# A change to a kernel

A Trainium2 kernel in Tile for eight cores. Each change is traced through the code before it is run; then its result is given, and at the end why.

## The inputs

From the reference program:

~~~python
D_MODEL = 2048
BATCH = 1
SEQ = 256
DEPTH = 1
DEC_BATCH = 1
DEC_SEQ = 512
PAST_LEN = 128
H_A = 8
DK_A = 128
DV_A = 128
W_A = H_A * DV_A
CONV_DIM = 2 * H_A * DK_A + H_A * DV_A
KCONV = 5
CHUNK = 64
H_B = 8
Q_LORA = 1536
KV_LORA = 512
D_NOPE = 128
D_ROPE = 64
DV_B = 128
W_B = H_B * DV_B
Q_BLOCK = 128
ROPE_THETA = 10000.0
EPS = 1e-6
IN_SPLITS = (CONV_DIM, W_A, H_A, H_A, H_A, H_A, Q_LORA, KV_LORA, D_ROPE, W_B, D_MODEL, D_MODEL)
N_IN = sum(IN_SPLITS)
kernel_name = 'hybrid_gdn_mla_gated_encoder'
_drawn_inputs = setup_float32
def setup_float32(seed: int = 0) -> dict:
    key = jax.random.key(0)
    ks = jax.random.split(key, 24)
    nrm = lambda k, shape, fan: jax.random.normal(k, shape, jnp.float32) * (fan ** -0.5)
    gain = lambda k, shape: 1.0 + 0.02 * jax.random.normal(k, shape, jnp.float32)
    def dt_bias(k):
        dt = jnp.exp(jax.random.uniform(k, (DEPTH, H_A), jnp.float32) * (math.log(0.1) - math.log(0.001)) + math.log(0.001))
        return dt + jnp.log(-jnp.expm1(-dt))
    def a_log(k):
        return jnp.log(jax.random.uniform(k, (DEPTH, H_A), jnp.float32, 1.0, 16.0))
    return {
        'x_prompt': jax.random.normal(ks[0], (BATCH, SEQ, D_MODEL), jnp.float32),
        'x_sample': jax.random.normal(ks[1], (DEC_BATCH, DEC_SEQ, D_MODEL), jnp.float32),
        'norm_in': gain(ks[2], (DEPTH, D_MODEL)),
        'w_in': nrm(ks[3], (DEPTH, D_MODEL, N_IN), D_MODEL),
        'conv_w': nrm(ks[4], (DEPTH, KCONV, CONV_DIM), KCONV),
        'a_log_f': a_log(ks[5]),
        'dt_bias_f': dt_bias(ks[6]),
        'a_log_b': a_log(ks[7]),
        'dt_bias_b': dt_bias(ks[8]),
        'o_norm_a': gain(ks[9], (DEPTH, DV_A)),
        'q_a_norm': gain(ks[10], (DEPTH, Q_LORA)),
        'w_q_b': nrm(ks[11], (DEPTH, Q_LORA, H_B * (D_NOPE + D_ROPE)), Q_LORA),
        'kv_a_norm': gain(ks[12], (DEPTH, KV_LORA)),
        'w_kv_b': nrm(ks[13], (DEPTH, KV_LORA, H_B * (D_NOPE + DV_B)), KV_LORA),
        'w_pa': nrm(ks[14], (DEPTH, W_A, D_MODEL), W_A),
        'w_pb': nrm(ks[15], (DEPTH, W_B, D_MODEL), W_B),
        'w_out': nrm(ks[16], (DEPTH, D_MODEL, D_MODEL), D_MODEL),
        'norm_f': gain(ks[17], (D_MODEL,)),
    }
def setup_float32(seed=0):
    import zlib
    import numpy as np
    out = dict(_drawn_inputs(seed))
    spreads = {}
    factors = {'norm_in': 5.514, 'o_norm_a': 28.193, 'q_a_norm': 8.0, 'kv_a_norm': 8.0, 'norm_f': 7.974}
    for name, (base, spread) in spreads.items():
        noise = np.random.default_rng([zlib.crc32(name.encode()), seed]).standard_normal(out[name].shape)
        drawn = base * np.exp(spread * noise) if base else spread * noise
        out[name] = __import__('jax').numpy.asarray(drawn.astype(out[name].dtype))
    for name, factor in factors.items():
        out[name] = (out[name] * factor).astype(out[name].dtype)
    return out
def setup_inputs():
    return {k: jnp.asarray(v).astype(jnp.bfloat16) for k, v in setup_float32(0).items()}
~~~

## The kernel

This version passes the check below. Parts that the changes do not touch are left out, as marked.

~~~python
from contextlib import ExitStack
# ... lines 2 to 7 stand in the diff
ALU = mybir.AluOpType
AX = mybir.AxisListType.X
ET = mybir.EngineType
GROUP = [list(range(8))]
EPS = 1e-6
NT = 6
ALL = ("core_a", "core_b", "hbm")
SEGS = ((0, 256), (256, 512))
def input_shard_spec():
    return {
        "w_q_b": (None, None, ALL),
        "w_kv_b": (None, None, ALL),
# ... lines 20 to 28 left out
def _consts():
    i = np.arange(128)
    tri = np.stack([(i[:, None] <= i[None, :]), (i[:, None] >= i[None, :])]).astype(np.float32)
# ... lines 32 to 34 left out
        same = (j // (2 * b)) == (c // (2 * b))
# ... lines 36 to 38 left out
    pos = np.concatenate([np.arange(256), np.arange(512)]).astype(np.float32)
    inv = (10000.0 ** (-np.arange(0, 64, 2, dtype=np.float32) / 64)).astype(np.float32)
    ang = pos[:, None] * inv[None, :]
    cs = np.stack([np.cos(ang), np.sin(ang)]).astype(np.float32)
    cs = cs.reshape(2, 6, 128, 32).transpose(2, 0, 1, 3).copy()
    return tri, lv, cs
def kernel(tc, ins, outs):
    nc = tc.nc
    with ExitStack() as es:
        pid = nc.partition_id()
        R = es.enter_context(tc.sbuf_pool(name="R", bufs=1))
        C = es.enter_context(tc.sbuf_pool(name="c", bufs=1))
        W = es.enter_context(tc.sbuf_pool(name="wk", bufs=1))
        RO = es.enter_context(tc.sbuf_pool(name="rot", bufs=2))
        PS = es.enter_context(tc.psum_pool(name="ps", bufs=3))
        es.enter_context(tc.manual_schedule(engines={ET.PE, ET.Activation, ET.DVE, ET.SP}))
        _body(tc, nc, ins, outs, pid, R, C, W, RO, PS)
def _body(tc, nc, ins, outs, pid, R, C, W, RO, PS):
    bf = ml_dtypes.bfloat16
    tri_np, lv_np, cs_np = _consts()
    cb = np.concatenate([np.eye(128, dtype=np.float32), lv_np.transpose(2, 0, 1, 3).reshape(128, 14 * 128),
                         tri_np.transpose(1, 0, 2).reshape(128, 256),
                         (tri_np.transpose(1, 0, 2).reshape(128, 256) - 1) * 30000], axis=1)
    cb_d = nc.inline_tensor(cb.astype(bf))
    cf_d = nc.inline_tensor(np.concatenate([tri_np.transpose(1, 0, 2).reshape(128, 256), cs_np.reshape(128, 384)], axis=1).copy())
    w_in = ins["w_in"][0]
    V, S, G, T, SY = nc.vector, nc.scalar, nc.gpsimd, nc.tensor, nc.sync
# ... lines 66 to 71 stand in the diff
        xt = R.tile([128, 2048], BF, offset=off, name=f"x{t}")
# ... lines 73 to 83 stand in the diff
    mneg = cbt[:, 2176:2432].rearrange("p (d c) -> p d c", d=2)
    gin = C.tile([128, 16], F32, name="gin")
    def load_w(slot, off, cols=128):
        wt = R.tile([128, 16, cols], BF, offset=(24 + 4 * slot) * K, name=f"w{off}")
        SY.dma_start(out=wt[:], in_=w_in[:, bass.ds(pid * cols + off, cols)].rearrange("(k p) c -> p k c", p=128))
        return wt
    O_A, O_Q, O_R, O_GA, O_GB, O_MA, O_MB = 4096, 4128, 6176, 3072, 6240, 7264, 9312
    cw = C.tile([128, 3, 5], BF, name="cw")
    cwf = C.tile([128, 3, 5], F32, name="cwf")
    for s in range(3):
        SY.dma_start(out=cw[:, s, :], in_=ins["conv_w"][0][:, bass.ds(pid * 128 + s * 1024, 128)].rearrange("k c -> c k"))
    wk = load_w(0, 1024)
    wq_a = load_w(1, 0)
    w32 = C.tile([128, 16, 32], BF, name="w32")
    SY.dma_start(out=w32[:], in_=w_in[:, O_A:O_A + 32].rearrange("(k p) c -> p k c", p=128))
    wabr = C.tile([128, 16, 68], BF, name="wabr")
    SY.dma_start(out=wabr[:, :, 4:68], in_=w_in[:, O_R:O_R + 64].rearrange("(k p) c -> p k c", p=128))
    wv = load_w(2, 2048)
    wlat = load_w(3, O_Q, 256)
    SY.dma_start(out=cbt[:, 128:], in_=cb_d[:, 128:])
    cft = C.tile([128, 640], F32, name="cft")
    SY.dma_start(out=cft[:], in_=cf_d[:, :])
    tri = cft[:, 0:256].rearrange("p (d c) -> p d c", d=2)
    cs = cft[:, 256:640].rearrange("p (a t c) -> p a t c", a=2, t=NT)
    hp = C.tile([128, 4], F32, name="hp")
    hpb = C.tile([128, 4], BF, name="hpb")
    for n, k in enumerate(("a_log_f", "a_log_b", "dt_bias_f", "dt_bias_b")):
        SY.dma_start(out=hpb[:, n:n + 1], in_=ins[k].broadcast_to((128, 1)))
    onab = C.tile([128, 1], BF, name="onab")
    SY.dma_start(out=onab[:], in_=ins["o_norm_a"].rearrange("o p -> p o"))
    lgain = C.tile([128, 16], BF, name="lgain")
    SY.dma_start(out=lgain[:, 0:12], in_=ins["q_a_norm"].rearrange("o (k p) -> p (o k)", p=128))
# ... lines 116 to 123 stand in the diff
    raws = []
    for s in range(3):
        rw = [R.tile([128, n + 4], BF, offset=108 * K + s * 1600 + sg * 544, name=f"raw{s}{sg}") for sg, (_, n) in enumerate(SEGS)]
        for sg, (_, n) in enumerate(SEGS):
            G.memset(rw[sg][:, 0:2], 0.0)
            G.memset(rw[sg][:, n + 2:n + 4], 0.0)
        raws.append(rw)
# ... lines 131 to 150 stand in the diff
        for k2 in range(8):
            pt = psum("gd", [128, 2, 256], BF)
# ... lines 153 to 159 stand in the diff
                for kk in range(2):
                    k = 2 * k2 + kk
                    S.activation(out=xnT[sg][:, k, c0:c0 + 256], in_=pt[:, kk, :], func=AF.Copy, scale=gin[:, k:k + 1])
    def project(wt, evac, c0=0, segs=(0, 1)):
        for sg in segs:
            n = SEGS[sg][1]
            pp = psum("acc", [128, n])
            for k in range(16):
                T.matmul(pp[:], lhsT=wt[:, k, c0:c0 + 128], rhs=xnT[sg][:, k, :], start=(k == 0), stop=(k == 15))
                if k % 4 == 3:
                    if k == 15:
                        evac(pp, sg)
                    yield 4 * n / 1950.0
# ... lines 173 to 190 stand in the diff
        def ev(pp, sg):
            t0, n = SEGS[sg]
# ... lines 193 to 214 stand in the diff
    for t in range(NT):
        pp = psum("acc", [128, 68])
        xt = xnT[0][:, :, t * 128:(t + 1) * 128] if t < 2 else xnT[1][:, :, (t - 2) * 128:(t - 1) * 128]
        for k in range(16):
            T.matmul(pp[:], lhsT=xt[:, k, :], rhs=wabr[:, k, :], start=(k == 0), stop=(k == 15))
# ... lines 220 to 225 stand in the diff
    wkv = R.tile([128, 4, 256], BF, offset=85 * K, name="wkv")
    SY.dma_start(out=wkv[:], in_=ins["w_kv_b"][0].rearrange("(k p) c -> p k c", p=128))
    G.tensor_tensor(out=wq[:], in0=wq[:], in1=lgain[:, 0:12].unsqueeze(2).broadcast_to((128, 12, 192)), op=ALU.mult)
    G.tensor_tensor(out=wkv[:], in0=wkv[:], in1=lgain[:, 12:16].unsqueeze(2).broadcast_to((128, 4, 256)), op=ALU.mult)
    V.tensor_copy(out=hp[:], in_=hpb[:])
    ona = C.tile([128, 1], F32, name="ona")
    V.tensor_scalar(out=ona[:], in0=onab[:], scalar1=0.5, scalar2=None, op0=ALU.mult)
    LW = 2 * 768 + 24
    lat_t = {}
    sg_t = [W.tile([128, 768], BF, name=f"sg{i}") for i in range(2)]
    gm = [W.tile([128, 768], BF, name=f"gm{m}") for m in range(4)]
    tail = {}
    def allgather(dst, src, pat="R p f -> S p R f"):
        with tc.collective(replica_groups=GROUP, shared_outs=[dst], sems=1) as cc:
            (recv,) = cc.sems
            inc = cc.remote_dma_broadcast_einops(dst, src, remote_sem=recv, repeat=pat)
            cc.wait_inc(recv, inc, acquire=[dst])
    def f_lat():
        lsendf = R.tile([128, LW // 2], F32, offset=96 * K, name="lsend")
        lsend = lsendf[:].bitcast(BF)
        sqs = [RO.tile([128, 768], BF, name="sq") for m in range(2)]
        for m in range(2):
            def ev(pp, sg, m=m):
                t0, n = SEGS[sg]
                V.tensor_copy(out=lsend[:, m * 768 + t0:m * 768 + t0 + n], in_=pp[:])
                S.activation(out=sqs[m][:, t0:t0 + n], in_=pp[:], func=AF.Square)
            yield from project(wlat, ev, c0=m * 128)
        yield 0.5
        st = psum("acc", [128, NT, 2])
        for t in range(NT):
            for m in range(2):
                T.matmul(st[:, t, m:m + 1], lhsT=sqs[m][:, t * 128:(t + 1) * 128], rhs=ones[:, 0:1], start=True, stop=True)
        V.tensor_copy(out=lsendf[:, 768:LW // 2], in_=st[:].rearrange("p t m -> p (t m)"))
        latgf = R.tile([128, 8, LW // 2], F32, offset=56 * K, name="latg")
        allgather(latgf[:], lsendf[:])
        lat_t["f"] = latgf
        yield 0.4
    def f_gates():
        for i, wt in enumerate((wga, wgb)):
            def ev(pp, sg, i=i):
                t0, n = SEGS[sg]
                th = RO.tile([128, 512], BF, name="thg")
# ... lines 268 to 273 stand in the diff
            if m == 1:
                wgm.append(load_w(0, O_MA, 256))
            def ev(pp, sg, m=m):
                t0, n = SEGS[sg]
                S.activation(out=gm[m][:, t0:t0 + n], in_=pp[:], func=AF.Tanh, scale=0.5)
                V.tensor_scalar(out=gm[m][:, t0:t0 + n], in0=gm[m][:, t0:t0 + n], scalar1=0.5, scalar2=0.5, op0=ALU.mult, op1=ALU.add)
            yield from project(wgm[m // 2], ev, c0=(m % 2) * 128)
    def f_att():
        latgf = lat_t["f"]
        latg = latgf[:].rearrange("p r f -> p (r f)").bitcast(BF).rearrange("p (r f) -> p r f", r=8)
        lst = latgf[:, :, 768:LW // 2]
        lss = W.tile([128, 2, NT], F32, name="lss")
        l2 = W.tile([128, 2, 12], F32, name="l2")
        V.tensor_reduce(out=l2[:, 0, :], in_=lst[:, 0:6, :].rearrange("p r f -> p f r"), axis=AX, op=ALU.add)
        V.tensor_reduce(out=l2[:, 1, :], in_=lst[:, 6:8, :].rearrange("p r f -> p f r"), axis=AX, op=ALU.add)
        V.tensor_reduce(out=lss[:].rearrange("p a t -> p (a t)"), in_=l2[:].rearrange("p a (t m) -> p (a t) m", m=2), axis=AX, op=ALU.add)
# ... lines 290 to 296 stand in the diff
        kt = R.tile([128, NT, 256], BF, offset=90 * K, name="kt")
        vt = R.tile([128, NT, 128], BF, offset=93 * K, name="vt")
        G.memset(qt[:, :, 192:256], 0.0)
        G.memset(kt[:, :, 192:256], 0.0)
        qpe = R.tile([128, NT, 64], F32, offset=96768, name="qpe")
        for t in range(NT):
            pk = psum("acc", [128, 256])
            for j in range(4):
                T.matmul(pk[:], lhsT=lat(12 + j, t), rhs=wkv[:, j, :], start=(j == 0), stop=(j == 3))
            S.activation(out=kt[:, t, 0:128], in_=pk[:, 0:128], func=AF.Copy, scale=lrs[:, 1, t:t + 1])
            V.tensor_scalar(out=vt[:, t, :], in0=pk[:, 128:256], scalar1=lrs[:, 1, t:t + 1], scalar2=None, op0=ALU.mult)
            yield 0.55
            pq = psum("acc", [128, 192])
            for j in range(12):
                T.matmul(pq[:], lhsT=lat(j, t), rhs=wq[:, j, :], start=(j == 0), stop=(j == 11))
                if j == 5:
                    yield 0.6
            S.activation(out=qt[:, t, 0:128], in_=pq[:, 0:128], func=AF.Copy, scale=lrs[:, 0, t:t + 1])
            V.tensor_scalar(out=qpe[:, t, :], in0=pq[:, 128:192], scalar1=lrs[:, 0, t:t + 1], scalar2=None, op0=ALU.mult)
            yield 0.6
        for src, dst in ((abr[:, :, 4:68], kt), (qpe, qt)):
            t1, t2 = src[:, :, 0:32], src[:, :, 32:64]
            a = RO.tile([128, NT, 32], F32, name="ra", bufs=1)
            b = RO.tile([128, NT, 32], F32, name="rb", bufs=1)
            G.tensor_tensor(out=a[:], in0=t1, in1=cs[:, 0], op=ALU.mult)
            G.tensor_tensor(out=b[:], in0=t2, in1=cs[:, 1], op=ALU.mult)
# ... lines 323 to 329 left out
        for n, (nm, src, c0) in enumerate((("k", kt, 0), ("q", qt, 0), ("kp", kt, 128), ("qp", qt, 128))):
            pt = psum("acc", [128, 768], BF)
            for t in range(NT):
                T.transpose(pt[:, t * 128:(t + 1) * 128], src[:, t, c0:c0 + 128], ident)
            dst = R.tile([128, 768], BF, offset=96 * K + 1536 * n, name=f"T{nm}")
# ... lines 335 to 343 left out
        def scores(t):
# ... lines 345 to 347 left out
            pp = psum("acc", [128, nk * 128])
# ... lines 349 to 359 left out
        def ptrans(t):
            k0, nk, pb = st[t]
            pt = psum("acc", [128, nk * 128], BF)
# ... lines 363 to 406 left out
    def chain():
        yield from f_lat()
        yield from f_gates()
        yield from f_mix()
    filler = chain()
    fstate = [0.0]
    def fill(us):
        fstate[0] += us
        while fstate[0] > 0:
            c = next(filler, None)
            if c is None:
                fstate[0] = 0.0
                return
            fstate[0] -= c
# ... lines 421 to 427 stand in the diff
        V.tensor_scalar(out=xg[:, d, :], in0=abr[:, :, d], scalar1=hp[:, 2 + d:3 + d], scalar2=None, op0=ALU.add)
    nal = W.tile([128, 2], F32, name="nal")
    S.activation(out=nal[:], in_=hp[:, 0:2], func=AF.Exp)
    S.activation(out=sp[:], in_=xg[:], func=AF.Abs)
    S.activation(out=sp[:], in_=sp[:], func=AF.Exp, scale=-1.0)
    S.activation(out=sp[:], in_=sp[:], func=AF.Ln, bias=1.0)
    V.scalar_tensor_tensor(out=xg[:], in0=xg[:], scalar=0.0, in1=sp[:], op0=ALU.max, op1=ALU.add)
    g = W.tile([128, 2, NT], F32, name="g")
    for d in range(2):
        V.tensor_scalar(out=g[:, d, :], in0=xg[:, d, :], scalar1=nal[:, d:d + 1], scalar2=-1.0, op0=ALU.mult, op1=ALU.mult)
    ghb = W.tile([128, 2, NT], BF, name="ghb")
# ... lines 439 to 459 stand in the diff
    T.matmul(pc[:, 12:24], lhsT=onesf[:], rhs=g[:].rearrange("p d t -> p (d t)"), start=True, stop=True)
    gc = W.tile([128, 24], F32, name="gc")
    V.tensor_copy(out=gc[:], in_=pc[:])
    egc = W.tile([128, 24], F32, name="egc")
    S.activation(out=egc[:], in_=gc[:], func=AF.Exp)
# ... lines 465 to 478 stand in the diff
        AT[d] = R.tile([128, 6, 128], BF, offset=47 * K + 1536 * d, name=f"AT{d}")
        aT[d] = R.tile([128, 6, 128], BF, offset=50 * K + 1536 * d, name=f"aT{d}")
        ke[d] = R.tile([128, 6, 128], BF, offset=53 * K + 1536 * d, name=f"ke{d}")
        qe[d] = R.tile([128, 6, 128], BF, offset=123 * K + 1536 * d, name=f"qe{d}")
        kdec[d] = R.tile([128, 6, 128], BF, offset=126 * K + 1536 * d, name=f"kdec{d}")
        dif = RO.tile([128, 6, 128], F32, name="dif", bufs=1)
        er = RO.tile([128, 6, 128], BF, name="er", bufs=1)
        for h in range(2):
            th_ = RO.tile([128, 3, 128], BF, name="trh")
            tl_ = RO.tile([128, 3, 128], BF, name="trl")
            for u in range(3):
# ... lines 490 to 492 left out
            pr = psum("gd", [128, 3, 128])
            T.matmul(pr[:].rearrange("p u c -> p (u c)"), lhsT=ones[:], rhs=th_[:].rearrange("p u c -> p (u c)"), start=True, stop=False)
            T.matmul(pr[:].rearrange("p u c -> p (u c)"), lhsT=ones[:], rhs=tl_[:].rearrange("p u c -> p (u c)"), start=False, stop=True)
            for u in range(3):
                t = h * 3 + u
                V.scalar_tensor_tensor(out=dif[:, t, :], in0=pr[:, u, :], scalar=gc[:, d * 6 + t:d * 6 + t + 1], in1=mneg[:, d, :],
                                       op0=ALU.subtract, op1=ALU.add)
            S.activation(out=er[:, h * 3:h * 3 + 3, :], in_=pr[:], func=AF.Exp)
            fill(1.0)
        S.activation(out=E[d][:], in_=dif[:], func=AF.Exp)
        G.tensor_tensor(out=qe[d][:].rearrange("p t c -> p (t c)"), in0=er[:].rearrange("p t c -> p (t c)"), in1=qT[:], op=ALU.mult)
    for t0, n in ((0, 2), (2, 4)):
        pg = psum("gd", [128, n, 128])
        pq = psum("gd", [128, n, 128])
        for u in range(n):
            sl = slice((t0 + u) * 128, (t0 + u + 1) * 128)
            T.matmul(pg[:, u, :], lhsT=kT[:, sl], rhs=kT[:, sl], start=True, stop=True)
            T.matmul(pq[:, u, :], lhsT=kT[:, sl], rhs=qT[:, sl], start=True, stop=True)
        for d in range(2):
            for u in range(n):
                V.scalar_tensor_tensor(out=AT[d][:, t0 + u, :], in0=pg[:, u, :], scalar=beta[:, d, t0 + u:t0 + u + 1],
                                       in1=E[d][:, t0 + u, :], op0=ALU.mult, op1=ALU.mult)
            V.tensor_tensor(out=aT[d][:, t0:t0 + n, :], in0=pq[:], in1=E[d][:, t0:t0 + n, :], op=ALU.mult)
        fill(1.5)
    def masked(l, d, eng):
        bt = RO.tile([128, 6, 128], BF, name=f"bt{d}")
        eng.tensor_tensor(out=bt[:], in0=AT[d][:], in1=lv[:, l, d, :].unsqueeze(1).broadcast_to((128, 6, 128)), op=ALU.mult)
        return bt
    def half(ap, b, par):
        return ap.rearrange("p t (n two b) -> p t n two b", two=2, b=b)[:, :, :, par, :]
    U, Tm = {}, {}
    for d in range(2):
        bt = masked(0, d, V)
        U[d] = R.tile([128, 6, 128], BF, offset=114 * K + 1536 * d, name=f"U{d}")
        V.tensor_tensor(out=U[d][:], in0=ident.unsqueeze(1).broadcast_to((128, 6, 128)), in1=bt[:], op=ALU.subtract)
        pt = psum("gd", [128, 6, 128], BF)
        for u in range(6):
            T.transpose(pt[:, u, :], U[d][:, u, :], ident)
# ... lines 531 to 544 stand in the diff
            for u in range(6):
                T.matmul(px[:, u, :], lhsT=bts[l, d][:, u, :], rhs=half(Tm[d][:], b, ev)[:, u], start=True, stop=True)
            S.activation(out=half(X[d][:], b, ev), in_=px[:].rearrange("p t (n b) -> p t n b", b=b), func=AF.Copy)
        fill(1.0)
        for d in range(2):
            ev, od = (0, 1) if d == 0 else (1, 0)
            pu = psum("gd", [128, 6, 64])
            for u in range(6):
                T.matmul(pu[:, u, :], lhsT=X[d][:, u, :], rhs=half(U[d][:], b, od)[:, u], start=True, stop=True)
            if l < 6:
                pw = psum("gd", [128, 6, 64])
                for u in range(6):
# ... lines 557 to 568 stand in the diff
        nwT[d] = R.tile([128, 6, 128], BF, offset=120 * K + 1536 * d, name=f"nwT{d}")
        for h in range(2):
            pw = psum("gd", [128, 3, 128])
            for u in range(3):
                T.matmul(pw[:, u, :], lhsT=ke[d][:, h * 3 + u, :], rhs=U[d][:, h * 3 + u, :], start=True, stop=True)
# ... lines 574 to 595 stand in the diff
        for ci, sg, d, tiles in act:
            t = tiles[step]
            Sb = state.get(ci)
            pv = psum("gd", [128, 128])
            T.matmul(pv[:], lhsT=U[d][:, t, :], rhs=vtok[:, t, :], start=True, stop=Sb is None)
            if Sb is not None:
                T.matmul(pv[:], lhsT=nwT[d][:, t, :], rhs=Sb[:], start=False, stop=True)
            vn = RO.tile([128, 128], BF, name=f"vn{ci}")
            S.activation(out=vn[:], in_=pv[:], func=AF.Copy, scale=beta[:, d, t:t + 1])
            vns[ci] = vn
        fill(0.6)
        for ci, sg, d, tiles in act:
            t = tiles[step]
            td = d * 6 + t
            Sb = state.get(ci)
            if step + 1 < len(tiles):
                pS = psum("gd", [128, 128])
                T.matmul(pS[:], lhsT=kdec[d][:, t, :], rhs=vns[ci][:], start=True, stop=True)
                Sn = RO.tile([128, 128], BF, name=f"S{ci}")
                if Sb is None:
                    V.tensor_copy(out=Sn[:], in_=pS[:])
# ... lines 617 to 632 stand in the diff
    for nm in ("w_pb", "w_pa"):
        wp[nm] = R.tile([128, 8, 256], BF, offset=(114 + 4 * len(wp)) * K, name=nm)
        SY.dma_start(out=wp[nm][:], in_=ins[nm][0].rearrange("(k p) c -> p k c", p=128))
    wo = R.tile([128, 16, 256], BF, offset=122 * K, name="wo")
    SY.dma_start(out=wo[:], in_=ins["w_out"][0].rearrange("(k p) c -> p k c", p=128))
    gf = W.tile([128, 256], BF, name="gf")
    SY.dma_start(out=gf[:], in_=ins["norm_f"].rearrange("(o c) -> o c", o=1).broadcast_to((128, 256)))
    fill(1000.0)
    obg = tail["obg"]
    mb = R.tile([128, 2, 768], BF, offset=29 * K, name="mb")
    for m in range(2):
        for (t0, n) in SEGS:
            pp = psum("acc", [128, n])
            for k in range(8):
                T.matmul(pp[:], lhsT=wp["w_pb"][:, k, m * 128:(m + 1) * 128], rhs=obg[:, k, t0:t0 + n], start=(k == 0), stop=(k == 7))
            V.tensor_tensor(out=mb[:, m, t0:t0 + n], in0=pp[:], in1=gm[m][:, t0:t0 + n], op=ALU.mult)
# ... lines 649 to 658 stand in the diff
            ms = R.tile([128, 2, 256], BF, offset=26 * K + 1024 * i, name=f"ms{i}")
            for m in range(2):
                pp = psum("acc", [128, 256])
                for k in range(8):
                    T.matmul(pp[:], lhsT=wp["w_pa"][:, k, m * 128:(m + 1) * 128], rhs=oag[:, k, sl], start=(k == 0), stop=(k == 7))
                tm = R.tile([128, 256], F32, offset=(95 + m) * K, name=f"tm{i}{m}")
                V.tensor_tensor(out=tm[:], in0=pp[:], in1=gm[2 + m][:, sl], op=ALU.mult)
                V.tensor_tensor(out=ms[:, m, :], in0=tm[:], in1=mb[:, m, sl], op=ALU.add)
# ... lines 667 to 673 stand in the diff
                pp = psum("acc", [128, 256])
                for j in range(16):
                    c0 = (j % 2) * 256 + u * 128
                    T.matmul(pp[:], lhsT=mgs[i][:, j // 2, c0:c0 + 128], rhs=wo[:, j, :], start=(j == 0), stop=(j == 15))
                y = R.tile([128, 256], F32, offset=(93 + t % 2) * K, name=f"y{t}")
                V.tensor_tensor(out=y[:], in0=pp[:], in1=xr[:, t, :], op=ALU.add)
# ... lines 680 to 696 stand in the diff
~~~

## The check

Each version is built for the chip and then run in the instruction-level simulator with its race detector on. The run must end, and the outputs must be finite and agree with the reference within bounds. A version can fail by a data race, a semaphore race, a deadlock, NaN or inf, wrong values, a read of memory that it has not written, or a refusal by the build. The simulator fills memory that was never written with NaN and refuses most reads of bytes that still belong to an earlier tile. Tile gives a tile its slot at its first write; tiles of one tag take their slots in the order in which the code first writes them, while other ready work may be reordered; a deadlock over slots is found when the kernel is built.

## Change 1, to the kernel above

~~~diff
--- before.py
+++ after.py
@@ -2,6 +2,7 @@
 import ml_dtypes
 import numpy as np
 from concourse import bass, mybir
+from concourse.libnrt import PhysicalAddress, get_dma_mask_from_physical, logical_to_physical_core_id
 BF = mybir.dt.bfloat16
 F32 = mybir.dt.float32
 AF = mybir.ActivationFunctionType
@@ -66,6 +67,8 @@
     K = 1024
     def psum(tag, shape, dt=F32, bufs=3):
         return PS.tile(shape, dt, tag=tag, name=tag, bufs=bufs)
+    zer = C.tile([128, 512], BF, name="zer")
+    G.memset(zer[:], 0.0)
     xs = []
     for t in range(NT):
         off = 44 * K + t * 4 * K if t < 3 else 80 * K + 512 + (t - 3) * 4 * K
@@ -73,11 +76,12 @@
         src = ins["x_prompt"][0, t * 128:(t + 1) * 128, :] if t < 2 else ins["x_sample"][0, (t - 2) * 128:(t - 1) * 128, :]
         SY.dma_start(out=xt[:], in_=src)
         xs.append(xt)
-        if t == 1:
+        if t == 2:
+            ginb = C.tile([128, 16], BF, name="ginb")
+            SY.dma_start(out=ginb[:], in_=ins["norm_in"].rearrange("o (k p) -> p (o k)", p=128))
+        if t == 0:
             cbt = C.tile([128, 128 + 1792 + 512], BF, name="cbt")
             SY.dma_start(out=cbt[:, 0:128], in_=cb_d[:, 0:128])
-            ginb = C.tile([128, 16], BF, name="ginb")
-            SY.dma_start(out=ginb[:], in_=ins["norm_in"].rearrange("o (k p) -> p (o k)", p=128))
     ident = cbt[:, 0:128]
     lv = cbt[:, 128:1920].rearrange("p (l d c) -> p l d c", l=7, d=2)
     trib = cbt[:, 1920:2176].rearrange("p (d c) -> p d c", d=2)
@@ -116,8 +120,6 @@
     SY.dma_start(out=lgain[:, 12:16], in_=ins["kv_a_norm"].rearrange("o (k p) -> p (o k)", p=128))
     ones = C.tile([128, 128], BF, name="ones")
     G.memset(ones[:], 1.0)
-    zer = C.tile([128, 512], BF, name="zer")
-    G.memset(zer[:], 0.0)
     onesf = C.tile([128, 128], F32, name="onesf")
     G.memset(onesf[:], 1.0)
     pidg = nc.gpsimd.partition_id()
@@ -131,20 +133,30 @@
     xnT = [R.tile([128, 16, 256], BF, offset=0, name="xnTP"), R.tile([128, 16, 512], BF, offset=8 * K, name="xnTS")]
     ss = C.tile([128, NT], F32, name="ss")
     rs = C.tile([128, NT], F32, name="rs")
-    def rsqrt(out, in_, scale):
-        S.activation(out=out, in_=in_, func=AF.Ln, scale=scale, bias=EPS)
-        S.activation(out=out, in_=out, func=AF.Exp, scale=-0.5)
-    def stats(t):
-        junk = R.tile([128, 2048], BF, offset=(64 + 4 * (t % 2)) * K, name=f"junk{t}")
-        if t % 2 == 0:
-            S.activation(out=junk[:], in_=xs[t][:], func=AF.Square, accum_out=ss[:, t:t + 1])
+    mhalf = C.tile([128, 16], F32, name="mhalf")
+    G.memset(mhalf[:], -0.5)
+    def rsqrt(out, in_, bias):
+        if bias:
+            G.tensor_scalar(out=out, in0=in_, scalar1=bias, scalar2=1.0, op0=ALU.add, op1=ALU.mult)
+            in_ = out
+        n = int(np.prod(out.shape[1:]))
+        mh = mhalf[:, 0:n]
+        if len(out.shape) == 3:
+            mh = mh.rearrange("p (a b) -> p a b", a=out.shape[1])
+        G.tensor_tensor(out=out, in0=in_, in1=mh, op=ALU.pow)
+    R2048 = float(np.sqrt(2048.0))
+    def stats(t, eng):
+        junk = R.tile([128, 2048], BF, offset=(60 + 4 * (t % 3)) * K, name=f"junk{t}")
+        if eng == "S":
+            S.activation(out=junk[:], in_=xs[t][:], func=AF.Square, scale=1.0 / R2048, accum_out=ss[:, t:t + 1])
         else:
-            V.tensor_tensor_reduce(out=junk[:], in0=xs[t][:], in1=xs[t][:], scale=1.0, scalar=0.0,
+            V.tensor_tensor_reduce(out=junk[:], in0=xs[t][:], in1=xs[t][:], scale=1.0 / 2048, scalar=0.0,
                                    op0=ALU.mult, op1=ALU.add, accum_out=ss[:, t:t + 1])
-    def scale(t0):
-        rsqrt(rs[:, t0:t0 + 2], ss[:, t0:t0 + 2], 1.0 / 2048)
-        for t in (t0, t0 + 1):
+    def scale(t, eng):
+        if eng == "V":
             V.tensor_scalar(out=xs[t][:], in0=xs[t][:], scalar1=rs[:, t:t + 1], scalar2=None, op0=ALU.mult)
+        else:
+            G.tensor_scalar(out=xs[t][:], in0=xs[t][:], scalar1=rs[:, t:t + 1], scalar2=1.0, op0=ALU.mult, op1=ALU.mult)
     def transp(t0):
         sg = 0 if t0 == 0 else 1
         c0 = 0 if t0 < 4 else 256
@@ -153,7 +165,7 @@
             for kk in range(2):
                 for q in range(2):
                     T.transpose(pt[:, kk, q * 128:(q + 1) * 128], xs[t0 + q][:, (2 * k2 + kk) * 128:(2 * k2 + kk + 1) * 128], ident)
-            if k2 % 2 == 0:
+            if k2 in (0, 2, 4, 6, 7):
                 V.tensor_tensor(out=xnT[sg][:, 2 * k2:2 * k2 + 2, c0:c0 + 256], in0=pt[:],
                                 in1=gin[:, 2 * k2:2 * k2 + 2].unsqueeze(2).broadcast_to((128, 2, 256)), op=ALU.mult)
             else:
@@ -173,18 +185,26 @@
     def run(gen):
         for _ in gen:
             pass
-    stats(0)
-    stats(1)
+    warm = C.tile([128, 1], F32, name="warm")
+    S.activation(out=warm[:], in_=zer[:, 0:1], func=AF.Exp)
+    stats(0, "S")
+    stats(1, "V")
+    rsqrt(rs[:, 0:2], ss[:, 0:2], EPS)
+    stats(2, "S")
+    scale(0, "V")
+    scale(1, "V")
+    stats(3, "V")
+    rsqrt(rs[:, 2:4], ss[:, 2:4], EPS)
     V.tensor_copy(out=gin[:], in_=ginb[:])
-    scale(0)
-    stats(2)
-    stats(3)
+    stats(4, "S")
     transp(0)
-    scale(2)
-    stats(4)
-    stats(5)
+    scale(3, "G")
+    scale(2, "V")
+    stats(5, "S")
+    rsqrt(rs[:, 4:6], ss[:, 4:6], EPS)
     transp(2)
-    scale(4)
+    scale(5, "G")
+    scale(4, "V")
     chan = [W.tile([128, 768], BF, name=f"ch{s}") for s in range(3)]
     caccs = {}
     def ev_conv(s):
@@ -193,22 +213,24 @@
             raw = raws[s][sg]
             S.activation(out=raw[:, 2:n + 2], in_=pp[:], func=AF.Copy)
             if sg == 0:
-                caccs[s] = R.tile([128, 768], F32, offset=(102 + 3 * (s % 2)) * K, name=f"cacc{s}")
+                caccs[s] = R.tile([128, 768], F32, offset=(105 if s == 0 else 102) * K, name=f"cacc{s}")
             acc = caccs[s]
             V.tensor_scalar(out=acc[:, t0:t0 + n], in0=raw[:, 0:n], scalar1=cwf[:, s, 0:1], scalar2=None, op0=ALU.mult)
             for k in range(1, 5):
                 V.scalar_tensor_tensor(out=acc[:, t0:t0 + n], in0=raw[:, k:k + n], scalar=cwf[:, s, k:k + 1],
                                        in1=acc[:, t0:t0 + n], op0=ALU.mult, op1=ALU.add)
-            if sg == 1:
-                th = RO.tile([128, 768], BF, name="th", bufs=1)
-                S.activation(out=th[:], in_=acc[:], func=AF.Tanh, scale=0.5)
-                V.scalar_tensor_tensor(out=chan[s][:], in0=th[:], scalar=1.0, in1=acc[:], op0=ALU.add, op1=ALU.mult)
         return ev
+    def silu(s):
+        acc = caccs[s]
+        th = RO.tile([128, 768], BF, name="th", bufs=1)
+        S.activation(out=th[:], in_=acc[:], func=AF.Tanh, scale=0.5)
+        V.scalar_tensor_tensor(out=chan[s][:], in0=th[:], scalar=1.0, in1=acc[:], op0=ALU.add, op1=ALU.mult)
     V.tensor_copy(out=cwf[:], in_=cw[:])
     run(project(wk, ev_conv(1), segs=(0,)))
     transp(4)
     run(project(wk, ev_conv(1), segs=(1,)))
     run(project(wq_a, ev_conv(0)))
+    silu(1)
     G.tensor_copy(out=wabr[:, :, 0:4].rearrange("p k (f o) -> p k f o", o=1),
                   in_=w32[:].rearrange("p k (f h) -> p k f h", f=4)[:, :, :, bass.ds(pidg, 1)])
     abr = W.tile([128, NT, 68], F32, name="abr")
@@ -220,6 +242,7 @@
         S.activation(out=abr[:, t, :], in_=pp[:], func=AF.Copy)
     wga = load_w(0, O_GA)
     run(project(wv, ev_conv(2)))
+    silu(0)
     wgb = load_w(1, O_GB)
     wq = R.tile([128, 12, 192], BF, offset=80 * K + 512, name="wq")
     SY.dma_start(out=wq[:], in_=ins["w_q_b"][0].rearrange("(k p) c -> p k c", p=128))
@@ -268,6 +291,8 @@
                 S.activation(out=th[:, 0:n], in_=pp[:], func=AF.Tanh, scale=0.5)
                 V.scalar_tensor_tensor(out=sg_t[i][:, t0:t0 + n], in0=th[:, 0:n], scalar=1.0, in1=pp[:], op0=ALU.add, op1=ALU.mult)
             yield from project(wt, ev)
+            if i == 0:
+                V.tensor_scalar(out=sg_t[0][:], in0=sg_t[0][:], scalar1=ona[:], scalar2=None, op0=ALU.mult)
     def f_gm():
         wgm = [load_w(2, O_MB, 256)]
         for m in range(4):
@@ -290,7 +315,7 @@
         lrs = W.tile([128, 2, NT], F32, name="lrs")
         V.tensor_scalar(out=lss[:, 0, :], in0=lss[:, 0, :], scalar1=1.0 / 1536, scalar2=None, op0=ALU.mult)
         V.tensor_scalar(out=lss[:, 1, :], in0=lss[:, 1, :], scalar1=1.0 / 512, scalar2=None, op0=ALU.mult)
-        rsqrt(lrs[:], lss[:], 1.0)
+        rsqrt(lrs[:], lss[:], EPS)
         def lat(j, t):
             return latg[:, j // 2, (j % 2) * 768 + t * 128:(j % 2) * 768 + (t + 1) * 128]
         qt = R.tile([128, NT, 256], BF, offset=87 * K, name="qt")
@@ -421,7 +446,6 @@
     beta = W.tile([128, 2, NT], F32, name="beta")
     S.activation(out=beta[:], in_=abr[:, :, 2:4].rearrange("p t d -> p d t"), func=AF.Tanh, scale=0.5)
     V.tensor_scalar(out=beta[:], in0=beta[:], scalar1=0.5, scalar2=0.5, op0=ALU.mult, op1=ALU.add)
-    fill(4.0)
     xg = W.tile([128, 2, NT], F32, name="xg")
     sp = W.tile([128, 2, NT], F32, name="sp")
     for d in range(2):
@@ -439,21 +463,48 @@
     glo = W.tile([128, 2, NT], F32, name="glo")
     V.tensor_copy(out=ghb[:], in_=g[:])
     V.tensor_tensor(out=glo[:], in0=g[:], in1=ghb[:], op=ALU.subtract)
-    nrm = [W.tile([128, 768], BF, name=f"nrm{s}") for s in range(2)]
-    rrs = {}
-    for s in (1, 0):
+    ktok = W.tile([128, NT, 128], BF, name="ktok")
+    qtok = W.tile([128, NT, 128], BF, name="qtok")
+    vtok = W.tile([128, NT, 128], BF, name="vtok")
+    kT = W.tile([128, 768], BF, name="kT")
+    qT = W.tile([128, 768], BF, name="qT")
+    def l2_a(s):
         sq = RO.tile([128, 768], BF, name="sq")
-        S.activation(out=sq[:], in_=chan[s][:], func=AF.Square)
-        rr = R.tile([128, 768], F32, offset=(102 + 3 * s) * K, name=f"rr{s}")
-        rrs[s] = rr
-        for (t0, n) in SEGS:
-            pp = psum("gd", [128, n])
-            T.matmul(pp[:], lhsT=ones[:], rhs=sq[:, t0:t0 + n], start=True, stop=True)
-            S.activation(out=rr[:, t0:t0 + n], in_=pp[:], func=AF.Ln, bias=4 * EPS)
-        S.activation(out=rr[:], in_=rr[:], func=AF.Exp, scale=-0.5, bias=(-0.5 * float(np.log(128.0)) if s == 0 else 0.0))
-        V.tensor_tensor(out=nrm[s][:], in0=chan[s][:], in1=rr[:], op=ALU.mult)
-        fill(1.0)
-    qT, kT = nrm
+        V.tensor_tensor(out=sq[:], in0=chan[s][:], in1=chan[s][:], op=ALU.mult)
+        return sq
+    def l2_b(s, sq):
+        pp = psum("gd", [128, NT])
+        for t in range(NT):
+            T.matmul(pp[:, t:t + 1], lhsT=sq[:, t * 128:(t + 1) * 128], rhs=ones[:, 0:1], start=True, stop=True)
+        nss = W.tile([128, NT], F32, name=f"nss{s}")
+        nrs = W.tile([128, NT], F32, name=f"nrs{s}")
+        m = 128.0 if s == 0 else 1.0
+        V.tensor_scalar(out=nss[:], in0=pp[:], scalar1=m, scalar2=4 * EPS * m, op0=ALU.mult, op1=ALU.add)
+        rsqrt(nrs[:], nss[:], 0.0)
+        pt = psum("gd", [128, NT, 128], BF)
+        for t in range(NT):
+            T.transpose(pt[:, t, :], chan[s][:, t * 128:(t + 1) * 128], ident)
+        return pt, nrs
+    def l2_c(s, pt, nrs):
+        V.tensor_tensor(out=(qtok, ktok)[s][:], in0=pt[:], in1=nrs[:].unsqueeze(2).broadcast_to((128, NT, 128)), op=ALU.mult)
+    def l2_d(s):
+        src, dst = (qtok, ktok)[s], (qT, kT)[s]
+        pt = psum("gd", [128, 768], BF)
+        for t in range(NT):
+            T.transpose(pt[:, t * 128:(t + 1) * 128], src[:, t, :], ident)
+        S.activation(out=dst[:], in_=pt[:], func=AF.Copy)
+    fill(6.0)
+    silu(2)
+    sqk = l2_a(1)
+    fill(1.0)
+    ck = l2_b(1, sqk)
+    sqq = l2_a(0)
+    fill(1.5)
+    l2_c(1, *ck)
+    cq = l2_b(0, sqq)
+    fill(1.5)
+    l2_c(0, *cq)
+    l2_d(1)
     pc = psum("gd", [128, 24])
     for d in range(2):
         T.matmul(pc[:, d * 6:d * 6 + 6], lhsT=tri[:, d, :], rhs=g[:, d, :], start=True, stop=True)
@@ -465,14 +516,13 @@
     kd = W.tile([128, 12], F32, name="kd")
     V.tensor_tensor(out=kd[:], in0=gc[:, 12:24], in1=gc[:, 0:12], op=ALU.subtract)
     S.activation(out=kd[:], in_=kd[:], func=AF.Exp)
-    ktok = W.tile([128, NT, 128], BF, name="ktok")
-    vtok = W.tile([128, NT, 128], BF, name="vtok")
-    for src, dst, sc_ in ((kT, ktok, 1.0), (chan[2], vtok, 0.5)):
-        pt = psum("gd", [128, 768], BF)
-        for t in range(NT):
-            T.transpose(pt[:, t * 128:(t + 1) * 128], src[:, t * 128:(t + 1) * 128], ident)
-        V.tensor_scalar(out=dst[:].rearrange("p t c -> p (t c)"), in0=pt[:], scalar1=sc_, scalar2=None, op0=ALU.mult)
-        fill(0.5)
+    fill(1.5)
+    l2_d(0)
+    pt = psum("gd", [128, 768], BF)
+    for t in range(NT):
+        T.transpose(pt[:, t * 128:(t + 1) * 128], chan[2][:, t * 128:(t + 1) * 128], ident)
+    S.activation(out=vtok[:].rearrange("p t c -> p (t c)"), in_=pt[:], func=AF.Copy, scale=0.5)
+    fill(1.0)
     E, qe, AT, aT, ke, kdec = {}, {}, {}, {}, {}, {}
     for d in range(2):
         E[d] = R.tile([128, 6, 128], BF, offset=44 * K + 1536 * d, name=f"E{d}")
@@ -531,14 +581,14 @@
         Tm[d] = R.tile([128, 6, 128], BF, offset=117 * K + 1536 * d, name=f"Tm{d}")
         S.activation(out=Tm[d][:], in_=pt[:], func=AF.Copy)
         fill(0.6)
-    bts = {(1, d): masked(1, d, G) for d in range(2)}
+    bts = {(1, d): masked(1, d, (V, G)[d]) for d in range(2)}
     for l in range(1, 7):
         b = 2 ** l
         X = {}
         for d in range(2):
             ev, od = (0, 1) if d == 0 else (1, 0)
             if l < 6:
-                bts[l + 1, d] = masked(l + 1, d, G)
+                bts[l + 1, d] = masked(l + 1, d, (V, G)[d])
             X[d] = RO.tile([128, 6, 128], BF, name=f"X{d}")
             G.memset(X[d][:], 0.0)
             px = psum("gd", [128, 6, 64])
@@ -557,12 +607,14 @@
                     T.matmul(pw[:, u, :], lhsT=U[d][:, u, :], rhs=half(X[d][:], b, ev)[:, u], start=True, stop=True)
                 V.tensor_tensor(out=half(Tm[d][:], b, ev), in0=half(Tm[d][:], b, ev), in1=pw[:].rearrange("p t (n b) -> p t n b", b=b), op=ALU.subtract)
             V.tensor_tensor(out=half(U[d][:], b, od), in0=half(U[d][:], b, od), in1=pu[:].rearrange("p t (n b) -> p t n b", b=b), op=ALU.subtract)
-        if l == 1:
+        if l == 1 or l == 2:
             for d in range(2):
                 for t in range(NT):
                     td = d * 6 + t
-                    G.tensor_scalar(out=ke[d][:, t, :], in0=ktok[:, t, :], scalar1=egc[:, td:td + 1], scalar2=1.0, op0=ALU.mult, op1=ALU.mult)
-                    G.tensor_scalar(out=kdec[d][:, t, :], in0=ktok[:, t, :], scalar1=kd[:, td:td + 1], scalar2=1.0, op0=ALU.mult, op1=ALU.mult)
+                    if l == 1:
+                        V.tensor_scalar(out=ke[d][:, t, :], in0=ktok[:, t, :], scalar1=egc[:, td:td + 1], scalar2=None, op0=ALU.mult)
+                    else:
+                        V.tensor_scalar(out=kdec[d][:, t, :], in0=ktok[:, t, :], scalar1=kd[:, td:td + 1], scalar2=None, op0=ALU.mult)
         fill(1.0)
     nwT = {}
     for d in range(2):
@@ -574,22 +626,31 @@
             S.activation(out=nwT[d][:, h * 3:h * 3 + 3, :], in_=pw[:], func=AF.Copy, scale=-1.0)
         fill(0.5)
     oa = W.tile([128, 768], BF, name="oa")
-    oP = [psum("ot", [128, 256], bufs=2), psum("ot", [128, 512], bufs=2)]
+    oP = [psum("ot", [128, 2, 128], bufs=2), psum("ot", [128, 4, 128], bufs=2)]
     for sg, (_, n) in enumerate(SEGS):
-        T.matmul(oP[sg][:], lhsT=zer[:, 0:128], rhs=zer[:, 0:n], start=True, stop=False)
+        T.matmul(oP[sg][:].rearrange("p t c -> p (t c)"), lhsT=zer[:, 0:128], rhs=zer[:, 0:n], start=True, stop=False)
     chains = [(0, 0, [0, 1]), (0, 1, [1, 0]), (1, 0, [2, 3, 4, 5]), (1, 1, [5, 4, 3, 2])]
     state = {}
-    ro = R.tile([128, 768], F32, offset=102 * K, name="ro")
-    tmp = R.tile([128, 768], F32, offset=105 * K, name="tmpo")
-    def o_norm(sg):
+    oss = W.tile([128, NT], F32, name="oss")
+    ors = W.tile([128, NT], F32, name="ors")
+    R128 = float(np.sqrt(128.0))
+    def o_norm1(sg):
         t0, n = SEGS[sg]
-        sq = RO.tile([128, 768], BF, name="sq")
-        S.activation(out=sq[:, 0:n], in_=oP[sg][:], func=AF.Square)
-        pp = psum("gd", [128, n])
-        T.matmul(pp[:], lhsT=ones[:], rhs=sq[:, 0:n], start=True, stop=True)
-        rsqrt(ro[:, t0:t0 + n], pp[:], 1.0 / 128)
-        V.scalar_tensor_tensor(out=tmp[:, t0:t0 + n], in0=oP[sg][:], scalar=ona[:], in1=ro[:, t0:t0 + n], op0=ALU.mult, op1=ALU.mult)
-        V.tensor_tensor(out=oa[:, t0:t0 + n], in0=tmp[:, t0:t0 + n], in1=sg_t[0][:, t0:t0 + n], op=ALU.mult)
+        for t in range(t0 // 128, (t0 + n) // 128):
+            junk = RO.tile([128, 128], BF, name="junko")
+            S.activation(out=junk[:], in_=oP[sg][:, t - t0 // 128, :], func=AF.Square, scale=1.0 / R128, accum_out=oss[:, t:t + 1])
+        c = slice(t0 // 128, (t0 + n) // 128)
+        rsqrt(ors[:, c], oss[:, c], EPS)
+        on = R.tile([128, n], BF, offset=102 * K + 1536 * sg, name=f"on{sg}")
+        V.tensor_tensor(out=on[:].rearrange("p (t c) -> p t c", c=128), in0=oP[sg][:],
+                        in1=ors[:, c].unsqueeze(2).broadcast_to((128, n // 128, 128)), op=ALU.mult)
+        return on
+    def o_norm2(sg, on):
+        t0, n = SEGS[sg]
+        pp = psum("gd", [128, n], BF)
+        for u in range(n // 128):
+            T.transpose(pp[:, u * 128:(u + 1) * 128], on[:, u * 128:(u + 1) * 128], ident)
+        V.tensor_tensor(out=oa[:, t0:t0 + n], in0=pp[:], in1=sg_t[0][:, t0:t0 + n], op=ALU.mult)
     for step in range(4):
         act = [(ci,) + c for ci, c in enumerate(chains) if step < len(c[2])]
         vns = {}
@@ -617,16 +678,19 @@
                 else:
                     V.scalar_tensor_tensor(out=Sn[:], in0=Sb[:], scalar=egc[:, 12 + td:13 + td], in1=pS[:], op0=ALU.mult, op1=ALU.add)
                 state[ci] = Sn
-            o0 = (t - 2 * sg) * 128
-            oo = oP[sg][:, o0:o0 + 128]
+            oo = oP[sg][:, t - 2 * sg, :]
             last = step + 1 == len(tiles)
-            T.matmul(oo, lhsT=vns[ci][:], rhs=aT[d][:, t, :], start=False, stop=False)
+            T.matmul(oo, lhsT=aT[d][:, t, :], rhs=vns[ci][:], start=False, stop=False)
             if Sb is not None:
-                T.matmul(oo, lhsT=Sb[:], rhs=qe[d][:, t, :], start=False, stop=last and d == 1)
+                T.matmul(oo, lhsT=qe[d][:, t, :], rhs=Sb[:], start=False, stop=last and d == 1)
         fill(0.6)
+        if step == 1:
+            onp = o_norm1(0)
         if step == 2:
-            o_norm(0)
-    o_norm(1)
+            o_norm2(0, onp)
+    ons = o_norm1(1)
+    fill(1.5)
+    o_norm2(1, ons)
     oag = R.tile([128, 8, 768], BF, offset=44 * K, name="oag")
     allgather(oag[:], oa[:])
     wp = {}
@@ -649,10 +713,11 @@
     xr = R.tile([128, NT, 256], BF, offset=32 * K, name="xr")
     SY.dma_start(out=xr[:, 0:2, :], in_=ins["x_prompt"][0, :, bass.ds(pid * 256, 256)].rearrange("(t p) c -> p t c", p=128))
     SY.dma_start(out=xr[:, 2:6, :], in_=ins["x_sample"][0, :, bass.ds(pid * 256, 256)].rearrange("(t p) c -> p t c", p=128))
-    mgs, fins = [], []
+    mgs, fins, pays = [], [], {}
     for i in range(3):
         mgs.append(R.tile([128, 8, 512], BF, offset=(56 + 8 * i) * K, name=f"mg{i}"))
-        fins.append(R.tile([128, 8, 2, 129], F32, offset=i * 8256, name=f"fin{i}"))
+        fins.append(R.tile([128, 7, 2, 129], F32, offset=i * 7232, name=f"fin{i}"))
+        G.memset(fins[i][:], 0.0)
     with tc.collective(replica_groups=GROUP, shared_outs=[x[:] for x in mgs + fins], sems=6) as cc:
         for i in range(3):
             sl = slice(i * 256, (i + 1) * 256)
@@ -667,7 +732,7 @@
             inc = cc.remote_dma_broadcast_einops(mgs[i][:], ms[:].rearrange("p m t -> p (m t)"), remote_sem=cc.sems[i], repeat="R p f -> S p R f")
             cc.wait_inc(cc.sems[i], inc, acquire=[mgs[i][:]])
         for i in range(3):
-            pay = R.tile([128, 2, 129], F32, offset=97 * K + 1056 * i, name=f"pay{i}")
+            pay = pays[i] = R.tile([128, 2, 129], F32, offset=97 * K + 1056 * i, name=f"pay{i}")
             payb = pay[:].rearrange("p t c -> p (t c)").bitcast(BF).rearrange("p (t c) -> p t c", t=2)
             for u in range(2):
                 t = 2 * i + u
@@ -680,17 +745,29 @@
                 V.tensor_tensor(out=payb[:, u, 0:256], in0=y[:], in1=gf[:], op=ALU.mult)
                 junk2 = R.tile([128, 256], BF, offset=101 * K, name=f"junk2{t}")
                 S.activation(out=junk2[:], in_=y[:], func=AF.Square, accum_out=pay[:, u, 128:129])
-            inc = cc.remote_dma_broadcast_einops(fins[i][:].rearrange("p r t c -> p r (t c)"), pay[:].rearrange("p t c -> p (t c)"),
-                                                 remote_sem=cc.sems[3 + i], repeat="R p f -> S p R f")
-            cc.wait_inc(cc.sems[3 + i], inc, acquire=[fins[i][:]])
+            for arm in tc.SwitchCoreId([ET.Pool], n=128):
+                rank = arm.logical % 8
+                base = arm.logical - rank
+                dst = PhysicalAddress.from_phys(logical_to_physical_core_id(base, arm.node_id_4))
+                if rank == 0:
+                    phys = [logical_to_physical_core_id(base + r, arm.node_id_4) for r in range(1, 8)]
+                    n = sum(get_dma_mask_from_physical(p, dst.phys).bit_count() for p in phys)
+                    cc.wait_inc(cc.sems[3 + i], n, acquire=[fins[i][:]])
+                else:
+                    cc.remote_dma(fins[i][:, rank - 1], pay[:], remote_sem=cc.sems[3 + i], pid=dst.pnc, routing_id=dst.rid,
+                                  dma_engine_mask=get_dma_mask_from_physical(arm.pa.phys, dst.phys))
     for i in range(3):
         fss = W.tile([128, 2], F32, name=f"fss{i}")
         V.tensor_reduce(out=fss[:], in_=fins[i][:, :, :, 128].rearrange("p r t -> p t r"), axis=AX, op=ALU.add)
-        rsqrt(fss[:], fss[:], 1.0 / 2048)
-        finb = fins[i][:].rearrange("p r t c -> p (r t c)").bitcast(BF).rearrange("p (r t c) -> p r t c", r=8, t=2)
+        V.tensor_tensor(out=fss[:], in0=fss[:], in1=pays[i][:, :, 128], op=ALU.add)
+        V.tensor_scalar(out=fss[:], in0=fss[:], scalar1=1.0 / 2048, scalar2=None, op0=ALU.mult)
+        rsqrt(fss[:], fss[:], EPS)
+        finb = fins[i][:].rearrange("p r t c -> p (r t c)").bitcast(BF).rearrange("p (r t c) -> p r t c", r=7, t=2)
+        payb = pays[i][:].rearrange("p t c -> p (t c)").bitcast(BF).rearrange("p (t c) -> p t c", t=2)
         for u in range(2):
             t = 2 * i + u
             yo = R.tile([128, 8, 256], BF, offset=(44 + 4 * (t % 3)) * K, name=f"yo{t}")
-            V.tensor_scalar(out=yo[:], in0=finb[:, :, u, 0:256], scalar1=fss[:, u:u + 1], scalar2=None, op0=ALU.mult)
+            V.tensor_scalar(out=yo[:, 0, :], in0=payb[:, u, 0:256], scalar1=fss[:, u:u + 1], scalar2=None, op0=ALU.mult)
+            V.tensor_scalar(out=yo[:, 1:8, :], in0=finb[:, :, u, 0:256], scalar1=fss[:, u:u + 1], scalar2=None, op0=ALU.mult)
             dst = outs[0][0, t * 128:(t + 1) * 128, :] if t < 2 else outs[1][0, (t - 2) * 128:(t - 1) * 128, :]
             SY.dma_start(out=dst, in_=yo[:].rearrange("p r c -> p (r c)"))
~~~

### Trace

1. Hunks in order.
- Import of three routing helpers.
- `zer` and its memset move to the front of pool `C`.
- The first identity DMA moves to t=0, and `ginb` to t=2.
- `rsqrt` becomes Pool add and pow with a new `mhalf`. `stats` folds in 1/2048, and its junk moves to 60K + 4K*(t%3). `scale` works on one tile on DVE or Pool.
- The `transp` evacuation split changes and the prologue order changes, with a `warm` Exp.
- `cacc` offsets swap, and `silu` leaves the evacuation.
- `sg_t[0]` is multiplied by `ona`; `lrs` uses the new `rsqrt`.
- `fill(4.0)` goes, and q/k normalisation is rewritten over the `sq` and `gd` tags.
- `masked` d=0 moves to DVE, and `ke`/`kdec` move to DVE.
- `oP` becomes token-major, and `o_norm` splits into two parts.
- `fins` shrinks to 7 ranks and is zeroed. The last broadcast becomes sends to rank 0. The final norm adds `pays`.

2. Prologue memory. x0..x2 occupy 44K..56K and x3..x5 80.5K..92.5K. Junk occupies 60K..72K, each 4K. Weight slot 3 ends at 44K. No bytes are shared with a live tile, and junk3 reuses junk0's 60K only after stats(0). `cbt` is created at t=0 before its readers; `ginb` is loaded at t=2 before `V.tensor_copy(out=gin[:]...`, which precedes `transp(0)`.

3. Are the statistics the same quantity? ACT squares x/sqrt(2048) and sums; DVE multiplies products by 1/2048. Both give the mean square, and Pool then forms (ms+EPS)^-0.5. Each pair's `rsqrt` follows both of its `stats`: 0,1; then 2,3; then 4,5. `scale(2)` and `scale(3)` precede `transp(2)`; 4 and 5 precede `transp(4)`. Values agree.

4. Are the Pool operands legal? PSUM is out of reach for GpSimd, as the Trainium skill's PSUM page says. The `rsqrt` inputs are `ss`, `lss`, `nss`, `oss`, `fss`, all SBUF tiles; `l2_b` first moves `pp` through DVE into `nss`. The largest size is 12 for `lrs`, under the 16 columns of `mhalf`, and the 3-D case is reshaped with a=2. The Trainium skill does not say whether Pool evaluates pow; the operands are plain fp32 of equal shape. A small build risk stays here.

5. Conv accumulators. The order is s=1 (102K), s=0 (105K), s=2 (102K). `silu(1)` is emitted before `project(wv, ev_conv(2))`, so cacc1's readers come before cacc2's first write. cacc2 lives until `silu(2)`, past `fill(6.0)`. During that fill `lsend` takes 96K..99.1K, so 102K is untouched. The removed `rr` had used the same area.

6. Could the `sq` tag (two slots) deadlock, since `f_lat` holds two? `fill(6.0)` consumes four trips of 0.525 and four of 1.05, 6.3 in all: m=0 is finished and `sqs[0]` written, but `sqs[1]` is not. `sqk` takes the second slot. `fill(1.0)` runs two trips. `l2_b(1)` reads `sqk` on PE, freeing it; `sqq` takes that slot. The next fill starts from about 1.15: two trips finish m=1 sg 0, whose ACT Square is the first write of `sqs[1]`. It needs `sqq` released, which happens in `l2_b(0)`. PE reaches that after four more matmuls into another `acc` buffer, and `sqq`'s producer is DVE, with no ACT work between. ACT therefore waits, then proceeds. Slots come from a free pool, so `sqq` need not take `sqs[0]`'s slot. No cycle.

7. `gd` has three buffers. pp1, pt1, pp0 fill them; pt0 needs pp1's, freed by the `nss` copy. pt1 is freed by `l2_c(1)`, emitted before `l2_b(0)`. `l2_d(1)`, `pc` and `l2_d(0)` each have printed evacuations. The tag does not stall for good.

8. q/k values. `chan` is twice silu, hence 4*EPS. For q, (128*ss + 512*EPS)^-0.5 gives the 1/sqrt(128). `pt` is token-major, so `nrs` per token broadcasts over channels; `l2_d` turns it back to [channel, token], as `qe`, `pg` and `pq` expect. `chan[2]` is written by `silu(2)` before its transposes.

9. Triangular solve. For d=0 the DVE `bt0` for l+1 takes the slot of l-1, whose PE reads were emitted a trip earlier. `ke` is written at l=1 and `kdec` at l=2, both before `nwT` and the scan.

10. Output orientation. `lhsT=aT` [s, tok] with `rhs=vns` [s, dv] gives [tok, dv]; `qe` with `Sb` does the same. `zer` opens the whole bank with `start=True`, and later matmuls accumulate. Chains 0 and 1 end at step 1, so `o_norm1(0)` then reads finished sums. `ot` keeps two banks, with three `gd` and three `acc`: eight. `on` at 102K and 103.5K meets no live `cacc`. After the transpose, partitions are dv, matching `sg_t[0]`, whose `ona` is also per dv.

11. Is `sg_t[0]` scaled before `o_norm2(0)`? The scaling line runs on the resume after 13.5+6.3=19.8 of filler. Fills by the scan sum to 12.5+4+3+1.2+12=32.7. It comes earlier, and DVE order holds it.

12. Final exchange. `fins` is 7*2*129*4=7224 bytes at a 7232 pitch, ending below 24K where `xnT` was; the filler is drained by `fill(1000.0)`. Does the memset race with a remote write? It precedes `tc.collective(... shared_outs=...mgs + fins...)`, which declares those tiles. Further, peers send `pay` only after `mgs` arrives from every core, including rank 0, whose Pool issues the broadcasts after the memsets.

13. Count and shapes: rank 0 waits on `cc.sems[3 + i]` for the sum of mask bits over ranks 1..7, and each sender uses the same mask function to the same target. Separate semaphores serve each i, and the wait needs all increments. `fins[i][:, rank - 1]` and `pay[:]` are both [128,2,129]. Rank 0 has nothing to send, so its Pool wait holds up no peer.

14. Other ranks read `fins` as zeros: finite, but their outputs hold only their own slice plus zeros. Whether those outputs are compared is not in the printed lines. The zeroing and the rank-0 wait show a design in which rank 0's output is the result. There, `yo[:, 0]` is its own columns and 1..7 the peers in rank order, with the squares summed over eight.

15. Space: growth is about 2.3 KiB (`qtok`, `junko`, small tiles); the total cannot be formed with the pools' left-out tiles.

16. No fault is established. The riskiest access is rank 0's read of `fins` after remote writes, closed by `cc.wait_inc(cc.sems[3 + i], n, acquire=[fins[i][:]])`. Residual risk lies in the other ranks' outputs, Pool pow and space. The forecast is a pass.

Verdict before the run: it passes the check (chance of passing: 75 in 100).

### Result

The version passed the check.

## Why change 1 passed

A near version deadlocked:

~~~text
concourse.bass_interp.DeadlockException: Deadlock detected!
Tile X0_1218 (needed by I-1219, InstMemset from kernel.py::593) is waiting for a slot of tag 'X0' (without tag= or offset=, a tile's tag is its name) of pool 'rot' (bufs=2); all of that tag's slots are held by X0_1058, X0_1142.
Tile X1_1230 (needed by I-1231, InstMemset from kernel.py::593) is waiting for a slot of tag 'X1' (without tag= or offset=, a tile's tag is its name) of pool 'rot' (bufs=2); all of that tag's slots are held by X1_1070, X1_1154.
[cut]
~~~

From that version to this one:

~~~diff
--- before.py
+++ after.py
@@ -214,5 +214,5 @@
             S.activation(out=raw[:, 2:n + 2], in_=pp[:], func=AF.Copy)
             if sg == 0:
-                caccs[s] = R.tile([128, 768], F32, offset=(102 + 3 * (s % 2)) * K, name=f"cacc{s}")
+                caccs[s] = R.tile([128, 768], F32, offset=(105 if s == 0 else 102) * K, name=f"cacc{s}")
             acc = caccs[s]
             V.tensor_scalar(out=acc[:, t0:t0 + n], in0=raw[:, 0:n], scalar1=cwf[:, s, 0:1], scalar2=None, op0=ALU.mult)
~~~

The likeliest break is cacc2's place. After the change `silu(s)` is no longer inside `ev`: `silu(1)` is written before `run(project(wv, ev_conv(2)))`, and `silu(0)` after it. While cacc2 is first written, cacc1's readers are therefore already queued ahead and cacc0's are not. The line `offset=(105 if s == 0 else 102) * K` makes cacc2 share 102K with cacc1, and leaves cacc0 alone at 105K.

The near version had `102 + 3 * (s % 2)`, so cacc2 lay on cacc0. DVE's `V.tensor_scalar(out=acc[:, t0:t0 + n], ...` for s=2 needed cacc0 released. That release needs the last read in `silu(0)`, a `V.scalar_tensor_tensor` later on DVE, whose order `manual_schedule` fixes. DVE waits on itself.

The printed part of the message names only X0 and X1: the third memset of each waits on two held slots. Likely those are downstream victims, since their readers sit behind the stuck DVE; the cacc pair is not named and part is cut. The one differing line ties it.

The earlier kernel had the same offsets, but ran the tanh and product inside `ev` at `sg == 1`, before cacc2 began. The deciding rule, from the code and the stated slot rule: a tile cannot take bytes whose last reader stands later on the same ordered engine.

The trace in hindsight. Step 5 decided it: "`silu(1)` is emitted before `project(wv, ev_conv(2))`".

Step 11 is false in "sum to 12.5+4+3+1.2+12=32.7". The two `fill(0.5)` calls of the nwT loop also precede the scan, giving 33.7; the conclusion stands.

Step 9 is inexact at l=1 in "whose PE reads were emitted a trip earlier": the l=0 `bt0` is read only by DVE's subtraction into `U[d]`, which stands earlier on DVE, so the conclusion stands.

Step 13 is false in "its Pool wait holds up no peer": this `cc.wait_inc` executes nothing on Pool. It makes later reads of `fins[i]` wait; after the join the largest count over the arms applies, and the join pads the others.

Step 14 guessed that rank 0's output is the result. The pass settles that the check accepts these outputs, that the Pool pow builds and simulates, and that the space of step 15 suffices. How the chip treats the pow was not run.

To carry over. When a change moves a tile's last reader later in an ordered engine's program, check every tile that shares its bytes: a successor's first write on that same engine must come after that reader in the code.
